# A change to a kernel

A Trainium2 kernel in Tile for eight cores. Each change is traced through the code before it is run; then its result is given, and at the end why.

## The inputs

From the reference program:

~~~python
D_MODEL = 1024
BATCH = 1
SEQ = 1024
DEPTH = 1
HEAD_DIM = 64
FOX_HEADS = 8
DIL_GROUPS = ((128, 1), (512, 4), (2048, 16))
DIL_HEADS_PER_GROUP = 4
N_DIL_GROUPS = len(DIL_GROUPS)
DIL_HEADS = N_DIL_GROUPS * DIL_HEADS_PER_GROUP
QK_HEADS = FOX_HEADS + DIL_HEADS
FOX_WIDTH = FOX_HEADS * HEAD_DIM
DIL_WIDTH = DIL_HEADS * HEAD_DIM
DIL_OUT_WIDTH = DIL_HEADS_PER_GROUP * HEAD_DIM
Q_BLOCK = 128
NUM_BUCKETS = 32
REL_MAX_DISTANCE = 2048
N_GROUPS = 4
EXPERTS_PER_GROUP = 8
N_EXPERTS = N_GROUPS * EXPERTS_PER_GROUP
TOP_K_IN_GROUP = 2
EXPERT_HIDDEN = D_MODEL // 2
MOE_BLOCK = 128
EPS = 1e-6
OFF_FOX_Q = 0
OFF_FOX_K = OFF_FOX_Q + FOX_WIDTH
OFF_FOX_V = OFF_FOX_K + FOX_WIDTH
OFF_FOX_F = OFF_FOX_V + FOX_WIDTH
OFF_DIL_Q = OFF_FOX_F + FOX_HEADS
OFF_DIL_K = OFF_DIL_Q + DIL_WIDTH
OFF_DIL_V = OFF_DIL_K + DIL_WIDTH
OFF_GATE_A = OFF_DIL_V + DIL_WIDTH
OFF_GATE_B = OFF_GATE_A + D_MODEL
N_IN = OFF_GATE_B + D_MODEL
kernel_name = 'hybrid_fox_dilated_hmoe_adaln'
def setup_float32(seed: int = 0) -> dict:
    key = jax.random.key(0)
    ks = jax.random.split(key, 21)
    def nrm(k, shape, scale):
        return jax.random.normal(k, shape, jnp.float32) * scale
    return {
        'x': nrm(ks[0], (BATCH, SEQ, D_MODEL), 1.0),
        'c': nrm(ks[1], (BATCH, D_MODEL), 1.0),
        'rel_bias_table': nrm(ks[2], (NUM_BUCKETS, DIL_HEADS), 0.5),
        'w_ada': nrm(ks[3], (DEPTH, D_MODEL, 6 * D_MODEL), D_MODEL ** -0.5),
        'b_ada': nrm(ks[4], (DEPTH, 6 * D_MODEL), 0.02),
        'norm1_g': 1.0 + nrm(ks[5], (DEPTH, D_MODEL), 0.02),
        'w_in': nrm(ks[6], (DEPTH, D_MODEL, N_IN), D_MODEL ** -0.5),
        'b_forget': 3.0 + nrm(ks[7], (DEPTH, FOX_HEADS), 0.1),
        'q_gain': 1.0 + nrm(ks[8], (DEPTH, QK_HEADS, HEAD_DIM), 0.02),
        'k_gain': 1.0 + nrm(ks[9], (DEPTH, QK_HEADS, HEAD_DIM), 0.02),
        'w_branch_a': nrm(ks[10], (DEPTH, FOX_WIDTH, D_MODEL), FOX_WIDTH ** -0.5),
        'w_branch_b': nrm(ks[11], (DEPTH, DIL_OUT_WIDTH, D_MODEL), DIL_OUT_WIDTH ** -0.5),
        'w_out': nrm(ks[12], (DEPTH, D_MODEL, D_MODEL), D_MODEL ** -0.5),
        'norm2_g': 1.0 + nrm(ks[13], (DEPTH, D_MODEL), 0.02),
        'w_router_group': nrm(ks[14], (DEPTH, D_MODEL, N_GROUPS), D_MODEL ** -0.5),
        'b_router_group': nrm(ks[15], (DEPTH, N_GROUPS), 0.01),
        'w_router_expert': nrm(ks[16], (DEPTH, D_MODEL, N_EXPERTS), D_MODEL ** -0.5),
        'b_router_expert': nrm(ks[17], (DEPTH, N_EXPERTS), 0.01),
        'w1': nrm(ks[18], (DEPTH, N_EXPERTS, D_MODEL, EXPERT_HIDDEN), D_MODEL ** -0.5),
        'w3': nrm(ks[19], (DEPTH, N_EXPERTS, D_MODEL, EXPERT_HIDDEN), D_MODEL ** -0.5),
        'w2': nrm(ks[20], (DEPTH, N_EXPERTS, EXPERT_HIDDEN, D_MODEL), EXPERT_HIDDEN ** -0.5),
    }
def setup_float32(seed=0):
    import zlib
    import numpy as np
    out = dict(_drawn_inputs(seed))
    spreads = {}
    factors = {'norm1_g': 3.046,
     'q_gain': 5.198,
     'k_gain': 4.619,
     'b_router_group': 62.49,
     'b_router_expert': 16.047,
     'norm2_g': 4.147}
    for name, (base, spread) in spreads.items():
        noise = np.random.default_rng([zlib.crc32(name.encode()), seed]).standard_normal(out[name].shape)
        drawn = base * np.exp(spread * noise) if base else spread * noise
        out[name] = __import__('jax').numpy.asarray(drawn.astype(out[name].dtype))
    for name, factor in factors.items():
        out[name] = (out[name] * factor).astype(out[name].dtype)
    return out
def setup_inputs():
    return {k: jnp.asarray(v).astype(jnp.bfloat16) for k, v in setup_float32(0).items()}
~~~

## The kernel

This version passes the check below. Parts that the changes do not touch are left out, as marked.

~~~python
import numpy as np
import concourse.bass as bass
import concourse.tile as tile
from concourse import mybir
F32 = mybir.dt.float32
F16 = mybir.dt.float16
BF = mybir.dt.bfloat16
ACT = mybir.ActivationFunctionType
ALU = mybir.AluOpType
AX = mybir.AxisListType
ALL8 = [list(range(8))]
NEG = -1.0e30
# ... lines 13 to 25 left out
def _bucket(dist):
    nb, md = 32, 2048
    me = nb // 2
    d = np.maximum(dist, 1).astype(np.float32)
    large = me + (np.log(d / me) / np.log(md / me) * (nb - me)).astype(np.int32)
    large = np.minimum(large, nb - 1)
    return np.where(dist < me, dist, large).astype(np.int32)
def _onehot(m, dil, ok):
    out = np.zeros((33, len(m)), np.float32)
    b = _bucket(np.clip(m, 0, None) * dil)
# ... lines 36 to 41 left out
def _consts():
    c = {}
    eye = np.eye(128, dtype=np.float32)
    q = np.arange(128)[:, None]
    k = np.arange(128)[None, :]
    c["eye"] = eye
    c["cmask"] = np.where(k <= q, 0.0, NEG)
    c["tri"] = (q <= k).astype(np.float32)
    c["stri"] = (q < k).astype(np.float32)
    c["ones"] = np.ones((128, 128), np.float32)
    pm0 = np.zeros((128, 128), np.float32)
    pm1 = np.zeros((128, 128), np.float32)
# ... lines 54 to 58 left out
    z = np.arange(640)
    m = 383 - z
    c["oh0"] = _onehot(m, 1, (m >= 0) & (m <= 128))
    z = np.arange(320)
# ... lines 63 to 65 left out
    c["oh2"] = _onehot(np.where(ok, m // 4, 0), 16, ok)
    c["oh"] = np.concatenate([c["oh0"], c["oh1"], c["oh2"]], 1)
    c["packb"] = np.concatenate([c[n] for n in ("cmask", "tri", "stri", "pm0", "pm1")], 1)
    c["iota"] = np.tile(np.arange(1024, dtype=np.float32)[None, :], (128, 1))
    tok = (np.arange(8)[None, :] * 128 + np.arange(128)[:, None]).astype(np.float32)
    c["tokid"] = tok
    return c
def kernel(tc: tile.TileContext, ins: dict, outs: list) -> None:
    nc = tc.nc
    out = outs[0]
    C = _consts()
# ... lines 77 to 79 left out
    V, S, G, T, D = nc.vector, nc.scalar, nc.gpsimd, nc.tensor, nc.sync
    x = ins["x"][0]
    w_in = ins["w_in"][0].rearrange("(k p) n -> p k n", p=128)
    from contextlib import ExitStack
    es = ExitStack()
    with es:
        cp = es.enter_context(tc.sbuf_pool(name="consts", bufs=1))
        bp_ = es.enter_context(tc.sbuf_pool(name="big", bufs=1))
        ap = cp
        def big(name, shape, dt, off, bufs=1, tag=None):
            kw = {"tag": tag} if tag else {}
            return bp_.tile(shape, dt, name=name, offset=int(off * 1024), bufs=bufs, **kw)
        dp = es.enter_context(tc.tile_pool(name="dram", bufs=1, space=bass.MemoryType.DRAM))
        def const(name, dt, eng=None):
            arr = C[name]
            t = cp.tile(list(arr.shape), dt, name="c_" + name)
            h = nc.inline_tensor(arr.astype(mybir.dt.np(dt)) if hasattr(mybir.dt, "np") else arr, name="k_" + name)
            (eng or G).dma_start(out=t[:], in_=h[:, :])
            return t
# ... lines 99 to 110 stand in the diff
        V.tensor_copy(eyef[:], eyeb[:])
        onesb = cp.tile([128, 128], BF, name="onesb")
        V.memset(onesb[:], 1.0)
        bada = cp.tile([48, 128], BF, name="bada")
        S.dma_start(out=bada[:], in_=ins["b_ada"][0].rearrange("(a p) -> a p", p=128))
        ngl = cp.tile([16, 128], BF, name="ngl")
        S.dma_start(out=ngl[0:8, :], in_=ins["norm1_g"][0].rearrange("(a p) -> a p", p=128))
        S.dma_start(out=ngl[8:16, :], in_=ins["norm2_g"][0].rearrange("(a p) -> a p", p=128))
        epst = cp.tile([128, 2], F32, name="epst")
# ... lines 120 to 126 left out
        for n, o, w in groups:
            wt[n] = big("w_" + n, [128, 8, w], BF, off)
            off += w * 16 / 1024
        wg = [big("wg%d" % i, [128, 8, 512], BF, 60.125 + 8 * i) for i in range(4)]
        def after(t, dep):
            D.dma_start(out=t.bitcast(F16), in_=dep)
        def load_w(i, dep=None):
# ... lines 134 to 137 left out
                g_ = i - len(groups)
                t, o, w = wg[g_], OFF_GA + 512 * g_, 512
            if dep is not None:
# ... lines 141 to 149 stand in the diff
        V.memset(tab[32:33, :], 1.0)
# ... lines 151 to 158 stand in the diff
        ps_cm = tc.psum_pool(name="ps1", bufs=1)
        pp = ps_cm.__enter__()
        ptx = pp.tile([128, 8, 128], BF, name="ptx", tag="tr", bufs=2)
        for k in range(8):
            T.transpose(ptx[:, k, :], xs[:, 128 * k:128 * k + 128], eyeb[:])
# ... lines 164 to 167 left out
        pss = pp.tile([128, 512], F32, name="pss", tag="pj", bufs=2)
        for k in range(8):
            T.matmul(pss[:, 0:128], onesb[:], sq[:, k, :], start=(k == 0), stop=(k == 7))
        rstd = cp.tile([128, 128], F32, name="rstd")
        def mk_rstd(dst, src):
            S.activation(dst, src, ACT.Sqrt, bias=epst[:, 0:1], scale=1.0 / 1024)
            V.reciprocal(dst, dst)
        mk_rstd(rstd[:], pss[:, 0:128])
        xn = big("xn", [128, 8, 128], F32, 121.125)
        V.tensor_tensor(xn[:], xT[:], rstd[:].unsqueeze(1).to_broadcast([128, 8, 128]), ALU.mult)
        cf = cp.tile([128, 8], F32, name="cf")
        th = cp.tile([128, 8], F32, name="cth")
        S.activation(th[:], csb[:], ACT.Exp, scale=-1.0)
        V.tensor_scalar(th[:], th[:], 1.0, 0.0, ALU.add, ALU.add)
        V.reciprocal(th[:], th[:])
        V.tensor_tensor(cf[:], th[:], csb[:], ALU.mult)
        chl = cp.tile([128, 8, 2], F16, name="chl")
        V.tensor_copy(chl[:, :, 0], cf[:])
        V.tensor_tensor(chl[:, :, 1], cf[:], chl[:, :, 0], ALU.subtract)
        pm = pp.tile([128, 512], F32, name="pmod", tag="pj", bufs=2)
# ... lines 188 to 191 left out
        mymod = cp.tile([128, 6], F32, name="mymod")
        pmc = cp.tile([128, 12], F32, name="pmc")
        V.tensor_copy(pmc[:], pm[:, 0:12])
        pmv = pmc[:].rearrange("p (j t) -> p j t", t=2)
        V.tensor_tensor(mymod[:], pmv[:, :, 0], pmv[:, :, 1], ALU.add)
        dep16 = cp.tile([1, 2], F16, name="dep16")
        V.tensor_copy(dep16[:, 0:1], mymod[0:1, 0:1])
        load_w(1, dep16[:, 0:1])
        allmod = cp.tile([128, 8, 6], F32, name="allmod")
        with tc.collective(replica_groups=ALL8, shared_outs=[allmod[:]], sems=1) as cc:
            inc = cc.remote_dma_broadcast_einops(allmod[:], mymod[:], remote_sem=cc.sems[0], repeat="R p f -> S p R f")
            cc.wait_inc(cc.sems[0], inc, acquire=[allmod[:]])
        pt0 = pp.tile([128, 8, 128], BF, name="ptb", tag="tr", bufs=2)
        T.transpose(pt0[:, 0, 0:48], bada[:], eyeb[0:48, 0:48])
        T.transpose(pt0[:, 1, 0:16], ngl[:], eyeb[0:16, 0:16])
        modT = cp.tile([128, 48], F32, name="modT")
        V.tensor_copy(dep16[:, 1:2], allmod[0:1, 7, 0:1])
        load_w(2, dep16[:, 1:2])
        load_w(3, dep16[:, 1:2])
        load_w(4, dep16[:, 1:2])
        gT = cp.tile([128, 16], F32, name="gT")
        V.tensor_copy(gT[:], pt0[:, 1, 0:16])
        V.tensor_tensor(modT[:], allmod[:].rearrange("p r f -> p (r f)"), pt0[:, 0, 0:48], ALU.add)
        a1 = cp.tile([128, 8], F32, name="a1")
        a2 = cp.tile([128, 8], F32, name="a2")
        V.scalar_tensor_tensor(a1[:], modT[:, 8:16], 1.0, gT[:, 0:8], ALU.add, ALU.mult)
        V.scalar_tensor_tensor(a2[:], modT[:, 32:40], 1.0, gT[:, 8:16], ALU.add, ALU.mult)
        b1, b2 = modT[:, 0:8], modT[:, 24:32]
# ... lines 220 to 225 stand in the diff
        V.tensor_copy(ghl[:, 0], gp[:])
        V.tensor_tensor(ghl[:, 1], gp[:], ghl[:, 0], ALU.subtract)
        for a in range(0, 1280, 512):
            b = min(1280, a + 512)
            p = pp.tile([128, 512], F32, name="pgain", tag="S", bufs=3)
# ... lines 231 to 235 left out
        def modulate(xn, a, b, hh, hl):
            for k in range(8):
                S.activation(hh[:, k, :], xn[:, k, :], ACT.Identity, bias=b[:, k:k + 1], scale=a[:, k:k + 1])
                V.tensor_scalar(xn[:, k, :], xn[:, k, :], a[:, k:k + 1], b[:, k:k + 1], ALU.mult, ALU.add)
# ... lines 240 to 242 left out
        FA, FD = 514, 896
        sendA = big("sendA", [128, 8, FA], F16, 132.25)
        sendD = big("sendD", [128, 8, FD], F16, 140.5)
        sDv = sendD[:].rearrange("p (j q) f -> p j q f", q=2)
        def proj(n, w):
            p = pp.tile([128, 512], F32, name="pj_" + n, tag="S", bufs=3)
# ... lines 249 to 253 left out
        def rms(pv, nh, gain_off, hlt, dup):
# ... lines 255 to 257 left out
            V.tensor_reduce(ss[:, 0:nh], sq_[:, 0:nh, :], AX.X, ALU.add)
# ... lines 259 to 261 left out
            if gain_off is None:
                V.tensor_tensor(qn[:, 0:nh, :], pv, ss[:, 0:nh].unsqueeze(2).to_broadcast([128, nh, 64]), ALU.mult)
            else:
                for h in range(nh):
                    V.scalar_tensor_tensor(qn[:, h, :], pv[:, h, :], ss[:, h:h + 1],
                                           gains[:, gain_off + 64 * h:gain_off + 64 * h + 64], ALU.mult, ALU.mult)
            S.activation(hlt[:, 0:nh, 0:64], qn[:, 0:nh, :], ACT.Copy)
            G.tensor_tensor(hlt[:, 0:nh, 64:128], qn[:, 0:nh, :], hlt[:, 0:nh, 0:64], ALU.subtract)
            if dup:
                G.tensor_copy(hlt[:, 0:nh, 128:192], hlt[:, 0:nh, 0:64])
        def trans(hlt, nh, off):
            p = pp.tile([128, 8, 128], F16, name="tr", tag="tr", bufs=2)
            for h in range(nh):
                T.transpose(p[:, h, :], hlt[:, h, off:off + 128], eyeh[:])
# ... lines 276 to 286 stand in the diff
        rms(p[:].rearrange("p (h e) -> p h e", e=64), 8, None, t, False)
        load_w(6, t[0:1, 0, 0:1])
        V.tensor_copy(sendA[:, :, 256:384], trans(t, 8, 0)[:])
        p = proj("fv", 512)
        pv = p[:].rearrange("p (h e) -> p h e", e=64)
        S.copy(sendA[:, :, 384:448], pv)
        load_w(7, sendA[0:1, 0, 384:385])
        V.tensor_tensor(sendA[:, :, 448:512], pv, sendA[:, :, 384:448], ALU.subtract)
# ... lines 295 to 297 left out
        V.tensor_tensor(z[:], p[:, 0:8], bfg[:], ALU.add)
        V.tensor_scalar(za[:], z[:], -1.0, 0.0, ALU.mult, ALU.add)
        V.tensor_tensor(za[:], za[:], z[:], ALU.min)
        S.activation(za[:], za[:], ACT.Exp)
        S.activation(za[:], za[:], ACT.Ln, bias=1.0)
# ... lines 303 to 308 stand in the diff
            for a in range(0, nv, 512):
                b = min(nv, a + 512)
                p = pp.tile([128, 512], F32, name="pbias", tag="pj", bufs=2)
                T.matmul(p[0:1, 0:b - a], tab[:, g:g + 1], oh[:, o0 + a:o0 + b], start=True, stop=True)
                V.tensor_copy(vec[:, a:b], p[0:1, 0:b - a])
            dv = dp.tile([1, 640], BF, name="dvec%d" % g)
            G.dma_start(out=dv[:, 0:nv], in_=vec[:, 0:nv])
            if g == 0:
                bt = cp.tile([128, w], BF, name="bt%d" % g)
                dv2 = dp.tile([1, 640], BF, name="dvec_s")
                G.dma_start(out=dv2[:, 0:638], in_=dv[:, bass.ds(1 - par, 638)])
                base = dv2[:, 0:1]
                src = bass.AP(base.tensor, base.offset, [[2, 128], [1, 384]])
                G.dma_start(out=bt[:], in_=src)
            else:
                base = dv[:, 0:1]
                src = bass.AP(base.tensor, base.offset, [[1, 64], [1, 256]])
                if g == 1:
                    bt12 = cp.tile([128, 2, 256], BF, name="bt12")
                G.dma_start(out=bt12[0:64, g - 1], in_=src)
                G.dma_start(out=bt12[64:128, g - 1], in_=src)
            bias.append(bt)
        rA = big("rA", [128, 8, FA], F16, 154.5)
        rD = big("rD", [128, 8, FD], F16, 162.75)
        with tc.collective(replica_groups=ALL8, shared_outs=[rA[:]], sems=1) as cc:
            inc = cc.remote_dma_broadcast_einops(rA[:], sendA[:], remote_sem=cc.sems[0], rearrange="R p S f -> S p R f")
            cc.wait_inc(cc.sems[0], inc, acquire=[rA[:]])
# ... lines 336 to 342 left out
        def cp_eng(o, i):
            cnt[0] += 1
            if cnt[0] % 2:
                V.tensor_copy(o, i)
            else:
                S.copy(o, i)
        def par_evac(tr, h0, off):
            for q in range(2):
                src = tr[:, h0:h0 + 4, :].rearrange("c j (i s q) -> c j q s i", q=2, s=2)[:, :, q]
                cp_eng(sDv[:, :, q, off:off + 64].rearrange("c j (s i) -> c j s i", s=2), src)
        def unit(kind, g, pv4):
            if kind == "q":
# ... lines 355 to 357 left out
                p_ = pp.tile([128, 8, 128], F16, name="tr", tag="tr", bufs=2)
# ... lines 359 to 363 left out
            elif kind == "k":
# ... lines 365 to 368 left out
                tr = trans(t, 4, 0)
                if g == 0:
                    for q in range(2):
                        cp_eng(sDv[:, :, q, K0[0]:K0[0] + 128], tr[:, 0:4, :])
                else:
                    par_evac(tr, 0, K0[g])
            else:
# ... lines 376 to 380 left out
                else:
                    t = new_hl()
                    S.copy(t[:, 0:4, 0:64], pv4)
# ... lines 384 to 393 stand in the diff
                V.tensor_tensor(lfp[:, b, :], lfp[:, b - 1, :], lfv[:, b - 1, :], ALU.add)
            lfs = ap.tile([128, 8], F32, name="lfs")
            V.tensor_tensor(lfs[:], lfp[:, :, 0], lfp[:, :, 1], ALU.add)
# ... lines 397 to 399 left out
            pc = pp.tile([128, 512], F32, name="pcum", tag="pj", bufs=2)
# ... lines 401 to 407 left out
            cr = ap.tile([8, 3, 128], F16, name="cr")
            V.tensor_scalar(cs[:], pc[0:8, 0:128], -1.0, 0.0, ALU.mult, ALU.add)
            for i in range(3):
                V.tensor_copy(cr[:, i, :], cs[:])
# ... lines 412 to 418 stand in the diff
            if gi == 3:
                fox_cum()
# ... lines 421 to 423 left out
        with tc.collective(replica_groups=ALL8, shared_outs=[rD[:]], sems=1) as cc:
            inc = cc.remote_dma_broadcast_einops(rD[:], sendD[:], remote_sem=cc.sems[0], rearrange="R p S f -> S p R f")
            cc.wait_inc(cc.sems[0], inc, acquire=[rD[:]])
        wa2 = big("wa2", [128, 8, 1024], BF, 0)
        wav = ins["w_branch_a"][0].rearrange("(h p) n -> p h n", p=64)
        wb2 = big("wb2", [128, 4, 1024], BF, 16)
        wbv = ins["w_branch_b"][0].rearrange("(h p) n -> p h n", p=64)
        wo = big("wo", [128, 8, 1024], BF, 24.125)
        def load_branch(dep, dep2):
            for t, v in ((wa2, wav), (wb2, wbv)):
                after(t[0:1, 0, 0:1], dep)
                D.dma_start(out=t[0:64], in_=v)
                after(t[64:65, 0, 0:1], dep2)
                D.dma_start(out=t[64:128], in_=v)
        load_branch(rD[0:1, 0, 0:1], rD[64:65, 0, 0:1])
        def load_wo(dep):
            after(wo[0:1, 0, 0:1], dep)
            D.dma_start(out=wo[:], in_=ins["w_out"][0].rearrange("(k p) n -> p k n", p=128))
        wr = cp.tile([128, 8, 36], BF, name="wr")
        D.dma_start(out=wr[:, :, 0:4], in_=ins["w_router_group"][0].rearrange("(k p) n -> p k n", p=128))
        D.dma_start(out=wr[:, :, 4:36], in_=ins["w_router_expert"][0].rearrange("(k p) n -> p k n", p=128))
# ... lines 445 to 451 stand in the diff
            t3 = big("w3_%d" % e, [128, 8, 512], BF, pieces[3 * e + 1])
            t2 = big("w2_%d" % e, [128, 4, 1024], BF, pieces[3 * e + 2])
            ew.append((t1, t3, t2))
        def load_piece(e, i, dep=None):
            if dep is not None:
                after(ew[e][i][0:1, 0, 0:1], dep)
            src = ins[("w1", "w3", "w2")[i]][0, e].rearrange("(k p) n -> p k n", p=128)
            D.dma_start(out=ew[e][i][:], in_=src)
# ... lines 460 to 467 stand in the diff
                V.tensor_reduce(nm[:, i:i + 1], sp, AX.X, ALU.max)
            if len(ranges) > 1:
                V.tensor_scalar(nm[:, 2:3], nm[:, 0:1], nm[:, 1:2], -1.0, ALU.max, ALU.mult)
            else:
                V.tensor_scalar(nm[:, 2:3], nm[:, 0:1], -1.0, 0.0, ALU.mult, ALU.add)
# ... lines 473 to 475 left out
            if len(ranges) > 1:
                V.tensor_tensor(l[:, 0:1], l[:, 0:1], l[:, 1:2], ALU.add)
            V.reciprocal(l[:, 3:4], l[:, 0:1])
            return l[:, 3:4]
        def finish(po, rl, q0):
            o = at.tile([128, 128], F32, name="o32", tag="o32", bufs=2)
            yhl = at.tile([128, 128], F16, name="yhl", tag="yhl", bufs=2)
            V.tensor_scalar(o[:, 0:64], po[:, 0:64], rl, 0.0, ALU.mult, ALU.add)
            V.scalar_tensor_tensor(o[:, 64:128], po[:, 64:128], rl, o[:, 0:64], ALU.mult, ALU.add)
            V.tensor_copy(yhl[:, 0:64], o[:, 64:128])
            V.tensor_tensor(yhl[:, 64:128], o[:, 64:128], yhl[:, 0:64], ALU.subtract)
            pt = pp.tile([128, 8, 128], F16, name="ptr", tag="tr", bufs=2)
            T.transpose(pt[:, 0, :], yhl[:], eyeh[:])
            return pt
        def transposes(P, cols, PT):
            pt = pp.tile([128, 8, 128], F16, name="ptr", tag="tr", bufs=2)
            for i, (lo, n) in enumerate(cols):
                T.transpose(pt[0:n, i, :], P[:, lo:lo + n], eyeh[:])
            full = [i for i, (lo, n) in enumerate(cols) if n == 128]
            nf = len(full)
            cp_eng(PT[:, 0:nf, :], pt[:, 0:nf, :])
            for i, (lo, n) in enumerate(cols):
                if n != 128:
                    cp_eng(PT[0:n, i, :], pt[0:n, i, :])
        tg = big("tg", [128, 2, 8, 128], F32, 176.75)
        gn = [0]
        def gate_work(n):
            for _ in range(n):
# ... lines 504 to 507 left out
                p = pp.tile([128, 256], F32, name="pg", tag="pg", bufs=1)
                for c2 in range(2):
                    c4 = 2 * (u % 2) + c2
                    for h in (hh, hl):
                        for k in range(8):
                            T.matmul(p[:, 128 * c2:128 * c2 + 128], wg[u // 2][:, k, 128 * c4:128 * c4 + 128], h[:, k, :],
                                     start=(h is hh and k == 0), stop=(h is hl and k == 7))
                c0 = 2 * (u % 4)
                S.activation(tg[:, u // 4, c0:c0 + 2, :], p[:].rearrange("p (c t) -> p c t", t=128), ACT.Tanh, scale=0.5)
        def fox_a(b):
            n = 128 * (b + 1)
            rngs = []
            for h0 in range(0, b + 1, 4):
                h1 = min(b + 1, h0 + 4)
# ... lines 522 to 532 stand in the diff
        def fox_b(b, st):
            P, rl = st
            PT = big("PT", [128, 8, 128], F16, 136.25, bufs=2, tag="PT")
            transposes(P, [(128 * c, 128) for c in range(b + 1)], PT)
            po = pp.tile([128, 512], F32, name="po", tag="pj", bufs=2)
            for c in range(b + 1):
# ... lines 539 to 546 stand in the diff
        vg = []
        qord = big("qord", [128, 6, 4, 128], F16, 142.25)
        def dil_prep():
            for g in (1, 2):
                vsrc = big("vsrc%d" % g, [128, 2, 256], F16, 149.25 + g)
                for s in range(2):
                    cp_eng(vsrc[:, s, :].rearrange("p (b i) -> p b i", i=32), rD[:, :, V0[g] + 32 * s:V0[g] + 32 * s + 32])
                vt = big("vg%d" % g, [128, 2, 2, 128], F16, 147.25 + 1 * g)
                pt = pp.tile([128, 8, 128], F16, name="ptr", tag="tr", bufs=2)
                for s in range(2):
                    for c in range(2):
                        T.transpose(pt[:, 2 * s + c, :], vsrc[:, s, 128 * c:128 * c + 128], eyeh[:])
                cp_eng(vt[:].rearrange("p s c e -> p (s c) e"), pt[:, 0:4, :])
                vg.append(vt)
            for g in range(3):
                for v, off in enumerate((Q0[g], QS[g])):
                    for s in range(2):
                        cp_eng(qord[:, 2 * g + v, :, 64 * s:64 * s + 64].rearrange("p b (c i) -> p b c i", i=32),
                               rD[:, :, off + 32 * s:off + 32 * s + 32].rearrange("p (b c) i -> p b c i", c=2))
        def dil_a(b):
            Sa = pp.tile([128, 512], F32, name="S", tag="S", bufs=3)
            Sb = pp.tile([128, 512], F32, name="S", tag="S", bufs=3)
# ... lines 569 to 587 left out
        def dil_b(b, st):
# ... lines 589 to 593 left out
            for g in (1, 2):
                base = 512 + (g - 1) * wg_
                for c in range((wg_ + 127) // 128):
                    n = min(128, wg_ - 128 * c)
                    if n == 128:
                        gparts[g].append((len(cols), n, c))
                        cols.append((base + 128 * c, n))
                    else:
                        short.append((g, base + 128 * c, n, c))
            for g, lo, n, c in short:
                gparts[g].append((len(cols), n, c))
                cols.append((lo, n))
            transposes(P, cols, PT)
            po = pp.tile([128, 512], F32, name="po", tag="pj", bufs=2)
            for g in (1, 2):
                for idx, n, c in gparts[g]:
                    for s in range(2):
                        T.matmul(po[64 * s:64 * s + 64, 0:128], PT[0:n, idx, 64 * s:64 * s + 64], vg[g - 1][0:n, s, c, :],
                                 start=(g == 1 and c == 0), stop=False, skip_group_check=True)
# ... lines 613 to 619 stand in the diff
        b2b = big("b2b", [128, 1024], F16, 126.125)
        g2b = big("g2b", [128, 1024], F16, 116.125)
        wrs = cp.tile([128, 2, 8, 36], F16, name="wrs")
        rcst = cp.tile([128, 36], F32, name="rcst")
        vecs = cp.tile([128, 32], F32, name="vecs")
        rows = big("rows", [32, 2, 128], F16, 128.125)
        def rows_prep():
            for i, v in enumerate((g1h[:], a2[:], b2, modT[:, 40:48])):
                G.tensor_copy(vecs[:, 8 * i:8 * i + 8], v)
            p = pp.tile([128, 512], F32, name="prow", tag="pj", bufs=2)
            T.transpose(p[0:32, 0:128], vecs[:], eyef[:])
            V.tensor_copy(rows[:, 0], p[0:32, 0:128])
            V.tensor_tensor(rows[:, 1], p[0:32, 0:128], rows[:, 0], ALU.subtract)
        def bcast(i, d2):
            dst = (g1b, a2b, b2b, g2b)[i]
# ... lines 635 to 643 stand in the diff
            wbs = big("wbs", [128, 2, 8, 36], F16, 130.5)
            for vec, dst in ((a2[:], wrs), (b2, wbs)):
                G.tensor_tensor(wtmp[:], wr[:], vec.unsqueeze(2).to_broadcast([128, 8, 36]), ALU.mult)
                G.tensor_copy(dst[:, 0], wtmp[:])
                G.tensor_tensor(dst[:, 1], wtmp[:], dst[:, 0], ALU.subtract)
            prc = pp.tile([128, 512], F32, name="prc", tag="pj", bufs=2)
            T.matmul(prc[:, 0:36], onesb[0:1, :], br[:], start=True, stop=False)
            for w_ in range(2):
# ... lines 652 to 706 stand in the diff
            lv = ml[:, 4 * c2:4 * c2 + 4, :].rearrange("p c t -> p (c t)")
            S.copy(hv, ta[:])
            V.tensor_tensor(lv, ta[:], hv, ALU.subtract)
        for i in range(9, 11):
            load_piece(i // 3, i % 3, mh[0:1, 0, 0:1])
# ... lines 712 to 715 left out
        xhT = big("xhT", [128, 8, 128], F16, 152.25)
        xlT = big("xlT", [128, 8, 128], F16, 154.25)
        u = big("u", [128, 1024], F32, 158.25)
# ... lines 719 to 725 stand in the diff
            V.tensor_tensor(xm[:, c0], p[:], g1b[:, c0], ALU.mult)
            V.tensor_tensor(xm[:, c0], xm[:, c0], xs[:, c0], ALU.add)
            S.copy(xh[:, c0], xm[:, c0])
            junk = big("junk", [128, 512], BF, 136.25, bufs=2, tag="junk")
            S.activation(junk[:], xm[:, c0], ACT.Square, accum_out=st[:, d2:d2 + 1])
# ... lines 731 to 737 stand in the diff
        V.tensor_tensor(st[:, 2:3], st[:, 0:1], st[:, 1:2], ALU.add)
        mk_rstd(st[:, 3:4], st[:, 2:3])
        rs2 = st[:, 3:4]
        h2t = big("h2t", [128, 1024], F16, 156.25)
# ... lines 742 to 753 stand in the diff
                T.matmul(pr[:, 0:36], m[:, k, :], wrs[:, w_, k, :], start=(n_ == 0), stop=(n_ == 23))
                n_ += 1
        lg = mg.tile([128, 36], F32, name="lg")
        V.scalar_tensor_tensor(lg[:], pr[:, 0:36], rs2, rcst[:], ALU.mult, ALU.add)
        sm = mg.tile([128, 16], F32, name="sm")
        V.tensor_reduce(sm[:, 0:1], lg[:, 0:4], AX.X, ALU.max)
        V.tensor_scalar(sm[:, 1:2], sm[:, 0:1], -1.0, 0.0, ALU.mult, ALU.add)
# ... lines 761 to 763 left out
        V.tensor_scalar(gm[:], lg[:, 0:4], sm[:, 0:1], -NEG, ALU.is_lt, ALU.mult)
# ... lines 765 to 770 left out
        V.tensor_scalar(sm[:, 3:4], t8[:, 0:1], -1.0, 0.0, ALU.mult, ALU.add)
        S.activation(sm[:, 4:5], t8[:, 1:2], ACT.Exp, bias=sm[:, 3:4])
        V.scalar_tensor_tensor(sm[:, 5:6], sm[:, 4:5], 1.0, sm[:, 2:3], ALU.add, ALU.mult)
# ... lines 774 to 777 left out
        V.tensor_scalar(W[:], elf, t8[:, 1:2], sm[:, 6:7], ALU.is_ge, ALU.mult)
        V.tensor_tensor(W[:], W[:], ee[:], ALU.mult)
        We = mg.tile([128, 8, 4], F32, name="We")
        with tc.collective(replica_groups=ALL8, shared_outs=[We[:]], sems=1) as cc:
# ... lines 782 to 794 stand in the diff
        V.tensor_scalar(posm[:], sel[:].rearrange("p b e -> p (b e)"), -4096.0, 4096.0, ALU.mult, ALU.add)
        V.tensor_tensor(posm[:], ppos[:, 0:32], posm[:], ALU.add)
        iw = mg.tile([128, 8, 4, 2], F16, name="iw")
        V.tensor_copy(iw[:, :, :, 0], tokid[:].unsqueeze(2).to_broadcast([128, 8, 4]))
        V.tensor_copy(iw[:, :, :, 1], We[:])
        ps_cm.__exit__(None, None, None)
        ps_cm = tc.psum_pool(name="ps4", bufs=1)
        pp = ps_cm.__enter__()
        Sel = big("Sel", [128, 8, 4, 128], F16, 132.25)
        for b in range(8):
            for e in range(4):
                V.tensor_scalar(Sel[:, b, e, :], iota[:, 0:128], posm[:, 4 * b + e:4 * b + e + 1], 0.0, ALU.is_equal, ALU.add)
        pidx = pp.tile([128, 512], F32, name="pidx", tag="m", bufs=4)
# ... lines 808 to 813 left out
        for e in range(4):
            V.tensor_scalar(SelW[:, e, :], iota[:], idw[:, 2 * e:2 * e + 1], idw[:, 2 * e + 1:2 * e + 2], ALU.is_equal, ALU.mult)
        xsel = big("xsel", [128, 8, 512], F16, 148.25)
        for k in range(8):
            p = pp.tile([128, 512], F32, name="pxs", tag="m", bufs=4)
            for b in range(8):
                T.matmul(p[:], h2a[:, b, 128 * k:128 * k + 128], Sel[:, b].rearrange("p e s -> p (e s)"), start=(b == 0), stop=(b == 7))
            cp_eng(xsel[:, k, :], p[:])
        ye = big("ye", [128, 4, 1024], BF, 162.75)
        acs = []
        for e in range(4):
            t1, t3, t2 = ew[e]
            p1 = pp.tile([128, 512], F32, name="p1", tag="m", bufs=4)
            p3 = pp.tile([128, 512], F32, name="p3", tag="m", bufs=4)
            for p_, tw in ((p1, t1), (p3, t3)):
# ... lines 829 to 834 left out
            V.scalar_tensor_tensor(th_[:], th_[:], 1.0, p1[:], ALU.add, ALU.mult)
            ac = big("ac", [128, 4, 128], BF, 140.25, bufs=4, tag="ac")
            V.scalar_tensor_tensor(ac[:].rearrange("p c t -> p (c t)"), th_[:], 0.5, p3[:], ALU.mult, ALU.mult)
            acs.append(ac)
        ND = 2
        CW = 1024 // ND
        offs = dict(part=(16, 40.25), rp=(24.25, 32.25), fin=(48.25, 92.125))
        rps = []
        def collect(d):
            ob = big("ob", [128, CW], BF, 186, bufs=2, tag="ob")
            p = pp.tile([128, 512], F32, name="pf", tag="m2", bufs=4)
            for r in range(8):
                T.matmul(p[:, 0:CW], eyeb[:], rps[d][:, r, :], start=(r == 0), stop=(r == 7))
            V.tensor_tensor(ob[:], p[:, 0:CW], xmt[:, CW * d:CW * d + CW], ALU.add)
            fin = big("fin%d" % d, [128, 8, CW], BF, offs["fin"][d])
            with tc.collective(replica_groups=ALL8, shared_outs=[fin[:]], sems=1) as cc:
                inc = cc.remote_dma_broadcast_einops(fin[:], ob[:], remote_sem=cc.sems[0], repeat="R p f -> S p R f")
                cc.wait_inc(cc.sems[0], inc, acquire=[fin[:]])
            D.dma_start(out=out[0].rearrange("(r p) d -> p r d", p=128)[:, :, CW * d:CW * d + CW], in_=fin[:])
        for d in range(ND):
            for e in range(4):
                p = pp.tile([128, 512], F32, name="py", tag="m2", bufs=4)
                for hc in range(4):
                    T.matmul(p[:, 0:CW], acs[e][:, hc, :], ew[e][2][:, hc, CW * d:CW * d + CW], start=(hc == 0), stop=(hc == 3))
                V.tensor_tensor(ye[:, e, CW * d:CW * d + CW], p[:, 0:CW], g2b[:, CW * d:CW * d + CW], ALU.mult)
            part = big("part%d" % d, [128, 8, CW], BF, offs["part"][d])
            for b in range(8):
                p = pp.tile([128, 512], F32, name="pc", tag="m2", bufs=4)
                for e in range(4):
                    T.matmul(p[:, 0:CW], SelW[:, e, 128 * b:128 * b + 128], ye[:, e, CW * d:CW * d + CW], start=(e == 0), stop=(e == 3))
                cp_eng(part[:, b, :], p[:, 0:CW])
            rp = big("rp%d" % d, [128, 8, CW], BF, offs["rp"][d])
            rps.append(rp)
            with tc.collective(replica_groups=ALL8, shared_outs=[rp[:]], sems=1) as cc:
                inc = cc.remote_dma_broadcast_einops(rp[:], part[:], remote_sem=cc.sems[0], rearrange="R p S f -> S p R f")
                cc.wait_inc(cc.sems[0], inc, acquire=[rp[:]])
# ... lines 871 to 873 left out
        ps_cm.__exit__(None, None, None)
~~~

## The check

Each version is built for the chip and then run in the instruction-level simulator with its race detector on. The run must end, and the outputs must be finite and agree with the reference within bounds. A version can fail by a data race, a semaphore race, a deadlock, NaN or inf, wrong values, a read of memory that it has not written, or a refusal by the build. The simulator fills memory that was never written with NaN and refuses most reads of bytes that still belong to an earlier tile. Tile gives a tile its slot at its first write; tiles of one tag take their slots in the order in which the code first writes them, while other ready work may be reordered; a deadlock over slots is found when the kernel is built.

## Change 1, to the kernel above

~~~diff
--- before.py
+++ after.py
@@ -99,12 +99,12 @@
         eyeb = const("eye", BF, S)
         csb = cp.tile([128, 8], BF, name="csb")
         D.dma_start(out=csb[:], in_=ins["c"][0].rearrange("(p k) -> p k", k=8))
-        xs = big("xs", [128, 1024], BF, 188.75)
-        D.dma_start(out=xs[:], in_=x)
         wada = big("wada", [128, 8, 768], BF, 92.125)
         wv = ins["w_ada"][0].rearrange("(p k) n -> p k n", k=8)
         D.dma_start(out=wada[:, 0:4, :], in_=wv[:, 0:4, :])
         S.dma_start(out=wada[:, 4:8, :], in_=wv[:, 4:8, :])
+        xs = big("xs", [128, 1024], BF, 188.75)
+        D.dma_start(out=xs[:], in_=x)
         eyeh = cp.tile([128, 128], F16, name="eyeh")
         V.tensor_copy(eyeh[:], eyeb[:])
         eyef = cp.tile([128, 128], F32, name="eyef")
@@ -141,9 +141,6 @@
                 after(t[0:1, 0, 0:1], dep)
             D.dma_start(out=t[:], in_=w_in[:, :, o:o + w])
         load_w(0)
-        grow = big("grow", [1, 2, 1280], BF, 104.125)
-        G.dma_start(out=grow[:, 0], in_=ins["q_gain"][0:1].rearrange("o h e -> o (h e)"))
-        G.dma_start(out=grow[:, 1], in_=ins["k_gain"][0:1].rearrange("o h e -> o (h e)"))
         bfg = cp.tile([128, 8], BF, name="bfg")
         G.dma_start(out=bfg[:], in_=ins["b_forget"][0:1, :].to_broadcast([128, 8]))
         tab = cp.tile([33, 3], BF, name="tab")
@@ -151,8 +148,6 @@
         rel = ins["rel_bias_table"].rearrange("b (g h) -> b g h", h=4)
         with nc.allow_non_contiguous_dma(reason="tiny table"):
             G.dma_start(out=tab[0:32, :].unsqueeze(2), in_=rel[:, :, bass.ds(jj, 1)])
-        oh = big("c_oh", [33, 1280], BF, 162.75)
-        G.dma_start(out=oh[:], in_=nc.inline_tensor(C["oh"].astype(mybir.dt.np(BF)), name="k_oh")[:, :])
         packb = const("packb", BF)
         cmask, tri, stri, pm0, pm1 = (packb[:, 128 * i:128 * i + 128] for i in range(5))
         tokid = const("tokid", F16)
@@ -220,6 +215,11 @@
         g1h = cp.tile([128, 8], F32, name="g1h")
         V.tensor_scalar(g1h[:], modT[:, 16:24], 0.5, 0.0, ALU.mult, ALU.add)
         gains = big("gains", [128, 1280], F32, 127.125)
+        grow = big("grow", [1, 2, 1280], BF, 104.125)
+        for i in range(2):
+            G.dma_start(out=grow[:, i, 0:1].bitcast(F16), in_=dep16[:, 0:1])
+        G.dma_start(out=grow[:, 0], in_=ins["q_gain"][0:1].rearrange("o h e -> o (h e)"))
+        G.dma_start(out=grow[:, 1], in_=ins["k_gain"][0:1].rearrange("o h e -> o (h e)"))
         gp = big("gp", [1, 1280], F32, 109.25)
         ghl = big("ghl", [1, 2, 1280], BF, 114.25)
         V.tensor_tensor(gp[:], grow[:, 0], grow[:, 1], ALU.mult)
@@ -276,11 +276,12 @@
             return p
         def new_hl():
             return big("hlt", [128, 8, 192], F16, 104.125, bufs=3, tag="hlt")
+        G.memset(sendA[64:128, :, 0:128], 1.0)
         p = proj("fq", 512)
         t = new_hl()
         rms(p[:].rearrange("p (h e) -> p h e", e=64), 8, 0, t, True)
         load_w(5, t[0:1, 0, 0:1])
-        V.tensor_copy(sendA[:, :, 0:128], trans(t, 8, 0)[:])
+        V.tensor_copy(sendA[0:64, :, 0:128], trans(t, 8, 0)[0:64])
         S.copy(sendA[:, :, 128:256], trans(t, 8, 64)[:])
         p = proj("fk", 512)
         t = new_hl()
@@ -303,6 +304,9 @@
         V.scalar_tensor_tensor(z[:], z[:], 0.0, za[:], ALU.min, ALU.subtract)
         V.tensor_copy(sendA[:, :, 512], z[:])
         V.tensor_tensor(sendA[:, :, 513], z[:], sendA[:, :, 512], ALU.subtract)
+        oh = big("c_oh", [33, 1280], BF, 162.75)
+        G.dma_start(out=oh[0:1, 0:1].bitcast(F16), in_=sendA[0:1, 0, 256:257])
+        G.dma_start(out=oh[:], in_=nc.inline_tensor(C["oh"].astype(mybir.dt.np(BF)), name="k_oh")[:, :])
         bias = []
         for g, (o0, nv, w) in enumerate(((0, 640, 384), (640, 320, 256), (960, 320, 256))):
             vec = big("vec%d" % g, [1, 640], BF, 165.5 + 1.5 * g)
@@ -384,10 +388,9 @@
                     V.tensor_tensor(t[:, 0:4, 64:128], pv4, t[:, 0:4, 0:64], ALU.subtract)
                     par_evac(trans(t, 4, 0), 0, V0[g])
         lfp = ap.tile([128, 8, 2], F32, name="lfp")
-        crow = cp.tile([3, 8, 128], F16, name="crow")
-        ones3 = cp.tile([3, 128], F16, name="ones3")
-        V.memset(ones3[:], 1.0)
+        k1 = cp.tile([67, 8, 128], F16, name="k1")
         def fox_cum():
+            G.tensor_copy(k1[0:64], rA[0:64, :, 256:384])
             lfv = rA[:, :, 512:514]
             V.memset(lfp[:, 0, :], 0.0)
             for b in range(1, 8):
@@ -412,7 +415,7 @@
                 if i < 2:
                     V.tensor_tensor(cs[:], cs[:], cr[:, i, :], ALU.subtract)
             for i in range(3):
-                G.dma_start(out=crow[i:i + 1, :, :], in_=cr[:, i, :])
+                G.dma_start(out=k1[64 + i:65 + i, :, :], in_=cr[:, i, :])
         units = [("q", 0), ("q", 1), ("q", 2), ("k", 0), ("k", 1), ("k", 2), ("v", 0), ("v", 1), ("v", 2)]
         for gi in range(5):
             p = proj("d%d" % gi, 512 if gi < 4 else 256)
@@ -445,7 +448,7 @@
         br = cp.tile([1, 36], BF, name="br")
         D.dma_start(out=br[:, 0:4], in_=ins["b_router_group"][0:1, :])
         D.dma_start(out=br[:, 4:36], in_=ins["b_router_expert"][0:1, :])
-        pieces = (40.25, 48.25, 92.125, 100.125, 108.125, 60.125, 68.125, 76.125, 84.125, 0, 8, 124.125)
+        pieces = (40.125, 48.125, 92.125, 100.125, 108.125, 60.125, 68.125, 76.125, 84.125, 0, 8, 124.125)
         ew = []
         for e in range(4):
             t1 = big("w1_%d" % e, [128, 8, 512], BF, pieces[3 * e])
@@ -460,8 +463,10 @@
         iota = big("iota", [128, 1024], F16, 118.25)
         D.dma_start(out=iota[:], in_=nc.inline_tensor(C["iota"].astype(mybir.dt.np(F16)), name="k_iota")[:, :])
         at = cp
-        sendB = big("sendB", [128, 8, 192], F16, 121.125)
-        rB = big("rB", [128, 8, 192], F16, 173.5)
+        sendB = big("sendB", [128, 8, 128], F16, 121.125)
+        sendY = big("sendY", [128, 8, 64], F16, 123.125)
+        rB = big("rB", [128, 8, 128], F16, 140.25)
+        rY = big("rY", [128, 8, 64], F16, 175.5)
         def softmax_exp(ranges, P):
             nm = at.tile([128, 4], F32, name="nm", tag="nm", bufs=4)
             for i, (sp, po) in enumerate(ranges):
@@ -522,11 +527,10 @@
                 Sp = pp.tile([128, 512], F32, name="S", tag="S", bufs=3)
                 o = Sp[:, 0:128 * (h1 - h0)]
                 rngs.append((o, 128 * h0))
-                T.matmul(o, rA[:, b, 0:128], rA[:, h0:h1, 256:384], start=True, stop=False)
+                T.matmul(o, rA[0:67, b, 0:128], k1[:, h0:h1, :], start=True, stop=False)
                 if h1 == b + 1:
                     T.matmul(Sp[:, 128 * (b - h0):128 * (h1 - h0)], eyeb[:], cmask, start=False, stop=False, skip_group_check=True)
-                T.matmul(o, rA[:, b, 128:256], rA[:, h0:h1, 256:384], start=False, stop=False)
-                T.matmul(o, ones3[:], crow[:, h0:h1, :], start=False, stop=True)
+                T.matmul(o, rA[:, b, 128:256], rA[:, h0:h1, 256:384], start=False, stop=True)
             P = big("P", [128, 1024], F16, 132.25, bufs=2, tag="P")
             rl = softmax_exp(rngs, P)
             return P, rl
@@ -539,8 +543,8 @@
                 T.matmul(po[:, 0:128], PT[:, c, :], rA[:, c, 384:512], start=(c == 0), stop=(c == b))
             pt = finish(po, rl, b)
             cp_eng(sendB[:, b, 0:128], pt[:, 0, :])
-            if b == 0:
-                load_wo(sendB[0:1, 0, 0:1])
+            if b == 7:
+                load_wo(sendB[0:1, 7, 0:1])
             if b in piece_at:
                 for i in piece_at[b]:
                     load_piece(i // 3, i % 3, sendB[0:1, b, 0:1])
@@ -613,7 +617,7 @@
             for c in range(nk):
                 T.matmul(po[:, 0:128], PT[:, c, :], rD[:, k0 + c, V0[0]:V0[0] + 128], start=False, stop=(c == nk - 1), skip_group_check=True)
             pt = finish(po, rl, b)
-            cp_eng(sendB[:, 2 * b:2 * b + 2, 128:192].rearrange("p c (s i) -> p c s i", s=2),
+            cp_eng(sendY[:, 2 * b:2 * b + 2, :].rearrange("p c (s i) -> p c s i", s=2),
                    pt[:, 0, :].rearrange("p (s c i) -> p c s i", s=2, c=2))
         g1b = big("g1b", [128, 1024], F32, 56.125)
         a2b = big("a2b", [128, 1024], F16, 124.125)
@@ -635,9 +639,9 @@
             p = pp.tile([128, 512], F32, name="pbc", tag="pj", bufs=2)
             for k in range(4):
                 r = 8 * i + 4 * d2 + k
-                for w_ in range(2):
+                for w_ in range(2 if i == 0 else 1):
                     T.matmul(p[:, 128 * k:128 * k + 128], eyeh[0:32, r:r + 1].to_broadcast([32, 128]), rows[:, w_],
-                             start=(w_ == 0), stop=(w_ == 1))
+                             start=(w_ == 0), stop=(w_ == (1 if i == 0 else 0)))
             S.copy(dst[:, 512 * d2:512 * d2 + 512], p[:])
         def router_prep():
             wtmp = big("wtmp", [128, 8, 36], F32, 129.125)
@@ -652,55 +656,59 @@
                 for k in range(8):
                     T.matmul(prc[:, 0:36], onesb[:], wbs[:, w_, k, :], start=False, stop=(w_ == 1 and k == 7))
             V.tensor_copy(rcst[:], prc[:, 0:36])
-        piece_at = {1: (0,), 2: (1,), 3: (2,), 4: (3,), 5: (4,)}
-        steps = [(fox_a, fox_b, b) for b in range(8)] + [(dil_a, dil_b, b) for b in range(4)]
+        piece_at = {6: (0,), 5: (1,), 4: (2,), 3: (3,), 2: (4,)}
+        steps = [(fox_a, fox_b, b) for b in (7, 6, 5, 4, 3, 2, 1, 0)] + [(dil_a, dil_b, b) for b in (3, 2, 1, 0)]
+        def a2a(dst, src):
+            with tc.collective(replica_groups=ALL8, shared_outs=[dst[:]], sems=1) as cc:
+                inc = cc.remote_dma_broadcast_einops(dst[:], src[:], remote_sem=cc.sems[0], rearrange="R p S f -> S p R f")
+                cc.wait_inc(cc.sems[0], inc, acquire=[dst[:]])
+        rows_prep()
         prev = None
         for n, (fa, fb, b) in enumerate(steps):
-            if n == 1:
-                rows_prep()
-            if n == 3:
-                router_prep()
-            if 3 <= n < 11:
-                bcast((n - 3) // 2, (n - 3) % 2)
             if n == 6:
                 dil_prep()
             st = fa(b)
-            if n % 3 != 2:
+            if n in (0, 1, 3, 5, 7, 9):
                 gate_work(1)
             if prev is not None:
                 prev[0](prev[1], prev[2])
+                if n == 8:
+                    a2a(rB, sendB)
             prev = (fb, b, st)
+            if n == 3:
+                router_prep()
         prev[0](prev[1], prev[2])
         gate_work(8)
-        with tc.collective(replica_groups=ALL8, shared_outs=[rB[:]], sems=1) as cc:
-            inc = cc.remote_dma_broadcast_einops(rB[:], sendB[:], remote_sem=cc.sems[0], rearrange="R p S f -> S p R f")
-            cc.wait_inc(cc.sems[0], inc, acquire=[rB[:]])
-        ps_cm.__exit__(None, None, None)
+        a2a(rY, sendY)
+        pas = []
+        for c2 in range(2):
+            pa = pp.tile([128, 512], F32, name="pa", tag="S", bufs=3)
+            for c4 in range(4):
+                c = 4 * c2 + c4
+                for h in range(8):
+                    T.matmul(pa[:, 128 * c4:128 * c4 + 128], wa2[:, h, 128 * c:128 * c + 128], rB[:, h, 0:128], start=(h == 0), stop=(h == 7))
+            ta = big("ta", [128, 512], F32, 154.5, bufs=2, tag="ta")
+            V.scalar_tensor_tensor(ta[:], tg[:, 0, 4 * c2:4 * c2 + 4, :].rearrange("p c t -> p (c t)"), 1.0, pa[:], ALU.add, ALU.mult)
+            pas.append(ta)
+        for n in range(8):
+            bcast(n // 2, n % 2)
         for i in range(5, 9):
-            load_piece(i // 3, i % 3, rB[0:1, 0, 0:1])
-        ps_cm = tc.psum_pool(name="ps3", bufs=1)
-        pp = ps_cm.__enter__()
+            load_piece(i // 3, i % 3, rY[0:1, 0, 0:1] if i > 6 else sendY[0:1, 4, 0:1])
         mg = cp
         mg = cp
         ydn = cp.tile([128, 4, 128], F16, name="ydn")
         for j in range(4):
-            V.tensor_copy(ydn[:, j, :].rearrange("c (i s q) -> c q s i", q=2, s=2), rB[:, 2 * j:2 * j + 2, 128:192].rearrange("c q (s i) -> c q s i", s=2))
+            V.tensor_copy(ydn[:, j, :].rearrange("c (i s q) -> c q s i", q=2, s=2), rY[:, 2 * j:2 * j + 2, :].rearrange("c q (s i) -> c q s i", s=2))
         mh = big("mh", [128, 8, 128], F16, 132.25)
         ml = big("ml", [128, 8, 128], F16, 134.25)
         for c2 in range(2):
-            pa = pp.tile([128, 512], F32, name="pa", tag="b", bufs=4)
-            pb = pp.tile([128, 512], F32, name="pb", tag="b", bufs=4)
+            pb = pp.tile([128, 512], F32, name="pb", tag="S", bufs=3)
             for c4 in range(4):
                 c = 4 * c2 + c4
-                o = pa[:, 128 * c4:128 * c4 + 128]
-                for h in range(8):
-                    T.matmul(o, wa2[:, h, 128 * c:128 * c + 128], rB[:, h, 0:128], start=(h == 0), stop=(h == 7))
-                o = pb[:, 128 * c4:128 * c4 + 128]
                 for j in range(4):
-                    T.matmul(o, wb2[:, j, 128 * c:128 * c + 128], ydn[:, j, :], start=(j == 0), stop=(j == 3))
-            ta = big("ta", [128, 512], F32, 136.25, bufs=2, tag="ta")
-            tb = big("tb", [128, 512], F32, 140.25, bufs=2, tag="tb")
-            V.scalar_tensor_tensor(ta[:], tg[:, 0, 4 * c2:4 * c2 + 4, :].rearrange("p c t -> p (c t)"), 1.0, pa[:], ALU.add, ALU.mult)
+                    T.matmul(pb[:, 128 * c4:128 * c4 + 128], wb2[:, j, 128 * c:128 * c + 128], ydn[:, j, :], start=(j == 0), stop=(j == 3))
+            ta = pas[c2]
+            tb = big("tb", [128, 512], F32, 144.25, bufs=2, tag="tb")
             V.scalar_tensor_tensor(tb[:], tg[:, 1, 4 * c2:4 * c2 + 4, :].rearrange("p c t -> p (c t)"), 1.0, pb[:], ALU.add, ALU.mult)
             G.tensor_tensor(ta[:], ta[:], tb[:], ALU.add)
             hv = mh[:, 4 * c2:4 * c2 + 4, :].rearrange("p c t -> p (c t)")
@@ -719,7 +727,7 @@
         st = mg.tile([128, 8], F32, name="st")
         for d2 in range(2):
             c0 = slice(512 * d2, 512 * d2 + 512)
-            p = pp.tile([128, 512], F32, name="pmix", tag="b", bufs=4)
+            p = pp.tile([128, 512], F32, name="pmix", tag="pj", bufs=2)
             for m in (mh, ml):
                 for c in range(8):
                     T.matmul(p[:], m[:, c, :], wo[:, c, c0], start=(m is mh and c == 0), stop=(m is ml and c == 7))
@@ -731,7 +739,7 @@
             V.tensor_tensor(xl[:, c0], xm[:, c0], xh[:, c0], ALU.subtract)
             G.tensor_tensor(u[:, c0], xm[:, c0], a2b[:, c0], ALU.mult)
             for src, dst in ((xh, xhT), (xl, xlT)):
-                pt = pp.tile([128, 4, 128], F16, name="pth", tag="t3", bufs=2)
+                pt = pp.tile([128, 4, 128], F16, name="pth", tag="tr", bufs=2)
                 for k in range(4):
                     T.transpose(pt[:, k, :], src[:, 512 * d2 + 128 * k:512 * d2 + 128 * k + 128], eyeh[:])
                 cp_eng(dst[:, 4 * d2:4 * d2 + 4, :], pt[:])
@@ -742,12 +750,11 @@
         for d2 in range(2):
             c0 = slice(512 * d2, 512 * d2 + 512)
             V.scalar_tensor_tensor(h2t[:, c0], u[:, c0], rs2, b2b[:, c0], ALU.mult, ALU.add)
-        load_piece(3, 2)
         h2a = big("h2a", [128, 8, 1024], F16, 24.25)
         with tc.collective(replica_groups=ALL8, shared_outs=[h2a[:]], sems=1) as cc:
             inc = cc.remote_dma_broadcast_einops(h2a[:], h2t[:], remote_sem=cc.sems[0], repeat="R p f -> S p R f")
             cc.wait_inc(cc.sems[0], inc, acquire=[h2a[:]])
-        pr = pp.tile([128, 512], F32, name="pr", tag="b", bufs=4)
+        pr = pp.tile([128, 256], F32, name="pr", tag="pg", bufs=1)
         n_ = 0
         for m, w_ in ((xhT, 0), (xhT, 1), (xlT, 0)):
             for k in range(8):
@@ -782,13 +789,14 @@
             inc = cc.remote_dma_broadcast_einops(We[:], W[:].rearrange("p (s f) -> p s f", f=4), remote_sem=cc.sems[0],
                                                  rearrange="R p S f -> S p R f")
             cc.wait_inc(cc.sems[0], inc, acquire=[We[:]])
+        load_piece(3, 2, We[0:1, 0, 0:1].bitcast(F16)[:, 0:1])
         sel = mg.tile([128, 8, 4], BF, name="sel")
         V.tensor_scalar(sel[:], We[:], 0.0, 0.0, ALU.is_gt, ALU.add)
         spf = mg.tile([128, 8, 4], BF, name="spf")
         V.memset(spf[:, 0, :], 0.0)
         for b in range(1, 8):
             V.tensor_tensor(spf[:, b, :], spf[:, b - 1, :], sel[:, b - 1, :], ALU.add)
-        ppos = pp.tile([128, 512], F32, name="ppos", tag="b", bufs=4)
+        ppos = pp.tile([128, 512], F32, name="ppos", tag="S", bufs=3)
         T.matmul(ppos[:, 0:32], stri, sel[:].rearrange("p b e -> p (b e)"), start=True, stop=False)
         T.matmul(ppos[:, 0:32], onesb[:], spf[:].rearrange("p b e -> p (b e)"), start=False, stop=True)
         posm = mg.tile([128, 32], F32, name="posm")
~~~

### Trace

1. The hunks, in order.
   - `xs` and its load move below the `wada` loads; offset 188.75 stays.
   - `grow` (104.125) moves below `gains`, with two marker DMAs from `dep16`.
   - `oh` (162.75) moves below the `sendA` columns, with one marker DMA.
   - `sendA[64:128, :, 0:128]` is set to 1.0, and only rows 0:64 of the q transposes are copied.
   - `crow` and `ones3` give way to `k1` [67, 8, 128].
   - `pieces[0]` and `pieces[1]` go from 40.25 and 48.25 to 40.125 and 48.125.
   - `sendB`/`rB` are split into `sendB`/`sendY` and `rB` (140.25)/`rY` (175.5).
   - Fox scores take two matmuls and a mask instead of three and a mask.
   - `load_wo` fires at b == 7; the step orders reverse; `piece_at` changes.
   - `bcast` uses one term for i > 0 and runs after the loop.
   - Pool `ps3` goes; `pa`, `pb`, `pmix`, `pth`, `pr` and `ppos` take tags of `ps1`. `ta` and `tb` move.
   - `load_piece(3, 2)` moves below the `We` collective.

2. `grow` and `oh`: is each marker legal, and is each tile written before it is read? `grow[:, i, 0:1].bitcast(F16)` is [1,1], as is `dep16[:, 0:1]`, written earlier by `V.tensor_copy(dep16[:, 0:1], ...)`. The full row loads follow and cover the marker bytes. `oh` takes its marker from `sendA[0:1, 0, 256:257]`, written by the k transpose copy; the inline load follows. No dtype cast occurs in either marker. Both close.

3. Fox scores: do the new operands still give the same sum?
   - `trans(t, 8, 0)` puts q-high on partitions 0:64 and q-low on 64:128. The new `sendA` keeps q-high and puts ones on 64:128.
   - At the receiver, `rA[0:67, b, 0:128]` is 64 q-high rows and three ones rows.
   - `k1[0:64]` is k-high by `G.tensor_copy(k1[0:64], rA[0:64, :, 256:384])`; `k1[64 + i:65 + i]` gets the three rows of `cr`. All 67 rows are written before `fox_a`.
   - The second matmul still gives low·high plus high·low. Only the low·low product is lost, a second-order term.
   - The flags run start on the first and stop on the second. For b = 7 the ranges are h0 = 0 and 4, each 512 columns, one bank; for b = 0 it is 128 columns.
   The sum holds.

4. PSUM: does the pool fit without `ps3`? Tags are tr (2), pj (2), S (3), pg (1): eight banks, the whole of PSUM as the Trainium skill gives it under its PSUM page. `pr` at [128, 256] F32 is 1 KiB, inside one bank. `pa` is consumed by its `ta` operation before S rotates round. No new tag is added.

5. Step order and collectives.
   - n = 0 runs `fox_a(7)`; n = 8 runs `fox_b(0)` and then `a2a(rB, sendB)`, so all eight columns of `sendB` exist.
   - `sendY` is filled by `dil_b` for b = 3, 2, 1, 0 (columns 6:8 down to 0:2); `a2a(rY, sendY)` comes after the last.
   - `gate_work` runs in six steps and then `gate_work(8)`; the old loop ran eight and then eight more, so its left-out lines must cap at the eight units that `wg[u // 2]` allows.
   Every sent column has a writer.

6. Moved offsets after the loop. `rB` is 140.25 to 142.25, between `PT` (ends 140.25) and `qord` (starts 142.25). `rY` is 175.5 to 176.5, inside `rD` (162.75 to 176.75), whose last reader is `dil_b(0)`, before it. `ta` is 154.5 to 158.5, over `rA`, last read at `fox_b(0)`. `tb` is 144.25 to 148.25, over `qord`, finished. `xlT` and `h2t` over `ta` are written after `ta`'s last read. None of these waits on something later.

7. The two moved pieces, in bytes. Question: does each 8 KiB tile clear its neighbours over its whole life?
   - `wo` is at 24.125 × 1024 = 24704 and takes 8 × 1024 × 2 = 16384, ending at 41088.
   - `w1_0` now starts at 40.125 × 1024 = 41088 and ends at 49280. It meets `wo` exactly.
   - `w3_0` starts at 49280 and ends at 57472 = 56.125 KiB, the start of `g1b`. This clears the 128 bytes by which the old 48.25 overran `g1b`.
   - `h2a = big("h2a", [128, 8, 1024], F16, 24.25)` starts at 24832, takes 16384 and ends at 41216 = 40.25 KiB.
   So `h2a` and `w1_0` share bytes 41088 to 41216 of each partition. With the old 40.25 they only touched.

8. Question: could `w1_0` be finished before `h2a` is first written?
   - `w1_0` is first written by `load_piece(0, 0, sendB[0:1, 6, 0:1])`, from `piece_at[6]` at n = 2, which needs only the projections done and `fox_b(6)`. It takes its slot there.
   - `h2a` is first written by its collective, much later in the code.
   - The readers of `w1_0` are the expert matmuls for e = 0, over `((p1, t1), (p3, t3))`, whose loop body is partly left out; they contract `xsel`, the gathered tokens.
   - `xsel` is produced by `T.matmul(p[:], h2a[:, b, ...], Sel[:, b]...)` and `cp_eng(xsel[:, k, :], p[:])`.
   Hence `h2a` needs `w1_0` released, the release needs the e = 0 matmuls, those need `xsel`, and `xsel` needs `h2a`. The cycle closes.

9. Question: could the reverse order save it, with `h2a` first and `w1_0` loaded after? The loads sit on the `D` queue. In the code `load_piece(0, 0, ...)` stands ahead of pieces 1 to 10, and its own dependency is met early in the attention loop. Nothing makes it wait for `h2a`. The old overlap of `w3_0` with `g1b` had no such cycle, since `g1b`'s last read (`xm`) does not need `w3_0`; that was a stall only.

10. Remaining places. `We[0:1, 0, 0:1].bitcast(F16)[:, 0:1]` is [1,1], legal. `w2_3` at 124.125 to 132.125 covers `a2b`, `b2b`, `rows` and `wbs`, all read before the `We` collective. `bcast` with one F16 term into F16 destinations loses only the low half.

11. Weighing. Arithmetic, PSUM tags and collectives hold. The move of `pieces[0]` by 128 bytes puts `w1_0` under the tail of `h2a`, and each then needs the other to go on. It does not depend on timing, and the slot cycle is of the kind found at build. The forecast is a deadlock.

Verdict before the run: it deadlocks (chance of passing: 4 in 100).

### Result

The version deadlocked.

~~~text
concourse.bass_interp.DeadlockException: Deadlock detected!
Tile h2a_1980 (needed by I-1981, InstRemoteDMABroadcastHostgenTriggerAnt from kernel.py::754) is waiting for a slot of tag 'offset=24832 bytes=16384 bufs=1 align_bytes=32' of pool 'big' (bufs=1); live tiles on the bytes of that tag's free slots: w1_0_821.
If tiles on the same bytes must be live at the same time, give one of them other bytes, for example with offset= or a larger ring window.
Core 0, ins I-1983, InstRemoteDMABroadcastHostgenTriggerAnt from kernel.py::755 deadlocked waiting for instruction I-1981, InstRemoteDMABroadcastHostgenTriggerAnt from kernel.py::754 to complete in instruction I-1983
Core 0, ins I-1984, InstRemoteWaitInc from kernel.py::756 deadlocked waiting for instruction I-1983, InstRemoteDMABroadcastHostgenTriggerAnt from kernel.py::755 to complete in instruction I-1984
Core 0, ins I-1984, InstRemoteWaitInc from kernel.py::756 deadlocked waiting for instruction I-1981, InstRemoteDMABroadcastHostgenTriggerAnt from kernel.py::754 to start in instruction I-1984
Core 0, ins I-2033, InstRemoteDMABroadcastHostgenTriggerAnt from kernel.py::788 deadlocked waiting for instruction I-1984, InstRemoteWaitInc from kernel.py::756 to start in instruction I-2033
Core 0, ins I-2034, InstRegisterAlu from kernel.py::788 deadlocked waiting for instruction I-1983, InstRemoteDMABroadcastHostgenTriggerAnt from kernel.py::755 to start in instruction I-2034
Core 0, ins I-2035, InstRemoteDMABroadcastHostgenTriggerAnt from kernel.py::789 deadlocked waiting for instruction I-2033, InstRemoteDMABroadcastHostgenTriggerAnt from kernel.py::788 to complete in instruction I-2035
Core 0, ins I-2035, InstRemoteDMABroadcastHostgenTriggerAnt from kernel.py::789 deadlocked waiting for instruction I-2034, InstRegisterAlu from kernel.py::788 to start in instruction I-2035
[cut]
~~~

## Trying a fix

Step 8 found this cycle: `h2a_1980` at byte 24832, size 16384, waits for `w1_0_821`, which starts at 41088 after change 1. Restoring 40.25 shifts the overlap onto `w3_0` or `g1b`; placing `h2a` at 24.125 ends it at 41088.

~~~diff
--- before.py
+++ after.py
@@ -751,5 +751,5 @@
             c0 = slice(512 * d2, 512 * d2 + 512)
             V.scalar_tensor_tensor(h2t[:, c0], u[:, c0], rs2, b2b[:, c0], ALU.mult, ALU.add)
-        h2a = big("h2a", [128, 8, 1024], F16, 24.25)
+        h2a = big("h2a", [128, 8, 1024], F16, 24.125)
         with tc.collective(replica_groups=ALL8, shared_outs=[h2a[:]], sems=1) as cc:
             inc = cc.remote_dma_broadcast_einops(h2a[:], h2t[:], remote_sem=cc.sems[0], repeat="R p f -> S p R f")
~~~

`h2a` now takes bytes 24704 to 41088, exactly those of `wo`, whose last reads are the `pmix` matmuls that precede `h2t`. It clears `wb2` and `w1_0`. The 128-byte overlaps of `rp1` with `w1_0` and `part1` with `w3_0` are harmless, since both pieces finish before those tiles need their slots. The remaining risk is a second fault behind the deadlock, in the moved `rB`, `rY` or `ta`, or in left-out lines; a pass is likelier. Chance of passing: 82 in 100.

The patched version passed the check.

The run confirms that the 128-byte shift removes the deadlock and that the moved `rB`, `rY` and `ta` hold in the check; the patched version was not run on a chip. The patch cures the fault. It gives up no part of the change and no overlap: `h2a` already waited for `wo`, which it covered from 24832. Restoring `pieces[0]` and `pieces[1]` instead would bring back the 128-byte overlap of `w3_0` with `g1b`, which after the change closes a cycle of its own.

## Why change 1 failed

The rule comes from the message's own advice: tiles that must be live at the same time need separate bytes. Before the change `w1_0` began at byte 41216, exactly where `h2a` ended, so the two touched without sharing any.

On a chip. The build stops while the instructions are being ordered, so no program exists and nothing reaches a chip.

The trace in hindsight. Steps 7 and 8 decided it. The message confirms the overlap and that `h2a` waits for `w1_0`; that the last readers of `w1_0` need `xsel` is read from the code.

Step 4 holds: both `ta` operations come before the first `pb` in the code, and with three slots for two `pa` and two `pb` tiles a slot of `pa` is taken again only after its `ta` has read it. The patched version has the same tags.

Step 9's remark on `g1b` holds for the version before the change, where `bcast` first wrote `g1b` ahead of `load_piece(0, 1, ...)`. After the change `w3_0` is first written ahead of `g1b`, so at 48.25 the overlap would close a cycle through `xm`, `h2a` and `xsel`. Hence `pieces[1]` stays at 48.125 as long as `w1_0`, `g1b` and the order of the first writes stay as they are.

Steps 5 and 8 rested partly on left-out lines: the cap in `gate_work` and the expert loop body. The passing run settles the new fox operands, markers and collectives as far as the check goes.

To carry over. When a change moves a tile given by a fixed offset, compare its new range in bytes, at both ends, with every other tile placed there. For each overlap, ask whether the first write of the tile written later must precede the last read of the tile written earlier.
